# A change to a kernel

A Trainium2 kernel in raw Bass. Each change is traced through the code before it is run; then its result is given, and at the end why.

## The inputs

From the reference program:

~~~python
D_MODEL = 1024
BATCH = 1
SEQ = 1024
DEPTH = 1
HEAD_DIM = 64
N_Q_HEADS = 8
N_KV_HEADS = 2
ATTN_WIDTH = N_Q_HEADS * HEAD_DIM
KV_WIDTH = N_KV_HEADS * HEAD_DIM
CONV_WIDTH = D_MODEL - ATTN_WIDTH
MIX_WIDTH = ATTN_WIDTH + CONV_WIDTH
CONV_KERNEL = 31
WINDOW = 128
BLOCK = 128
ROPE_THETA = 10000.0
EPS = 1e-6
IN_WIDTH = ATTN_WIDTH + 2 * KV_WIDTH + ATTN_WIDTH + 2 * CONV_WIDTH + CONV_WIDTH
kernel_name = "hybrid_swa_sink_conformer_adaln"
_drawn_inputs = setup_inputs
def setup_inputs(seed: int = 0) -> dict:
    key = jax.random.key(seed)
    ks = jax.random.split(key, 16)
    f32 = jnp.float32
    n = lambda k, shape, s: jax.random.normal(k, shape, f32) * s
    return {
        "x": n(ks[0], (BATCH, SEQ, D_MODEL), 1.0),
        "c": n(ks[1], (BATCH, D_MODEL), 1.0),
        "w_ada": n(ks[2], (DEPTH, D_MODEL, 3 * D_MODEL), 0.5 * D_MODEL ** -0.5),
        "b_ada": n(ks[3], (DEPTH, 3 * D_MODEL), 0.02),
        "norm_w": 1.0 + n(ks[4], (DEPTH, D_MODEL), 0.02),
        "w_in": n(ks[5], (DEPTH, D_MODEL, IN_WIDTH), D_MODEL ** -0.5),
        "q_norm_w": 1.0 + n(ks[6], (DEPTH, HEAD_DIM), 0.02),
        "k_norm_w": 1.0 + n(ks[7], (DEPTH, HEAD_DIM), 0.02),
        "sinks": n(ks[8], (DEPTH, N_Q_HEADS), 0.5),
        "conv_w": n(ks[9], (DEPTH, CONV_KERNEL, CONV_WIDTH), CONV_KERNEL ** -0.5),
        "conv_b": n(ks[10], (DEPTH, CONV_WIDTH), 0.02),
        "ln_w": 1.0 + n(ks[11], (DEPTH, CONV_WIDTH), 0.02),
        "ln_b": n(ks[12], (DEPTH, CONV_WIDTH), 0.02),
        "w_out": n(ks[13], (DEPTH, MIX_WIDTH, D_MODEL), MIX_WIDTH ** -0.5),
    }
def setup_inputs(seed=0):
    import zlib
    import numpy as np
    out = dict(_drawn_inputs(seed))
    spreads = {}
    factors = {'b_ada': 7.04,
     'norm_w': 8.0,
     'q_norm_w': 8.0,
     'k_norm_w': 8.0,
     'sinks': 64.0,
     'conv_b': 26.486,
     'ln_w': 39.335,
     'ln_b': 40.595}
    for name, (base, spread) in spreads.items():
        noise = np.random.default_rng([zlib.crc32(name.encode()), seed]).standard_normal(out[name].shape)
        drawn = base * np.exp(spread * noise) if base else spread * noise
        out[name] = __import__('jax').numpy.asarray(drawn.astype(out[name].dtype))
    for name, factor in factors.items():
        out[name] = (out[name] * factor).astype(out[name].dtype)
    return out
~~~

## The kernel

This version passes the check below. Parts that the changes do not touch are left out, as marked.

~~~python
from contextlib import ExitStack
import numpy as np
import concourse.bass as bass
from concourse import mybir
F32 = mybir.dt.float32
F32R = mybir.dt.float32r
U8 = mybir.dt.uint8
ALU = mybir.AluOpType
ACT = mybir.ActivationFunctionType
AX = mybir.AxisListType
P = 128
D = 1024
S = 1024
HALF = 512
KT = D // P
NT = S // P
DH = 64
NH = 8
NKV = 2
GRP = NH // NKV
TAPS = 31
PAD = TAPS - 1
# ... lines 23 to 28 left out
def build(nc, x, c, w_ada, b_ada, norm_w, w_in, q_norm_w, k_norm_w, sinks,
          conv_w, conv_b, ln_w, ln_b, w_out, rope_rows, out):
    base = 16512
    def at(name, shape, dtype, offset):
        return nc.alloc_sbuf_tensor_at(name, [P] + shape, dtype, offset=base + offset)
    H_AT, W_AT, RAW_AT, XG_AT, C_AT, S_AT = 0, 65536, 131072, 143360, 176128, 201216
    Z_AT = W_AT
# ... lines 36 to 43 stand in the diff
    vrows = at("vrows", [P], F32, Z_AT)
    cwrows = at("cwrows", [512], F32, Z_AT + 512)
    h32 = at("h32", [2, HALF], F32, Z_AT + 2560)
    junk = at("junk", [D], F32, Z_AT + 6656)
    ada_acc = at("ada_acc", [2, 2, 2 * P], F32, Z_AT + 10752)
    gdiag = at("gdiag", [NT, P], F32, Z_AT + 8192)
    raw = at("raw", [3, 1024], F32, RAW_AT)
    xs = at("xs", [NT, D], F32, XG_AT)
    att = at("att", [NCT, S], F32, XG_AT)
    gb = at("gb", [NCT, S], F32, XG_AT + 16384)
    gacc = at("gacc", [D], F32, XG_AT + 16384)
    sel1 = at("sel1", [NH, P], F32, XG_AT + 16384 + 12288)
    xr = at("xr", [NT, D], F32, XG_AT)
    z = at("z", [NCT, ZW], F32, C_AT)
    cacc = at("cacc", [2, S], F32, C_AT + 4 * 4 * ZW)
    slab = at("slab", [3, KT, 2, P], F32, C_AT)
    lnbuf = at("lnbuf", [2, ZW], F32, C_AT + 2 * 4 * ZW)
    v = at("v", [5, P], F32, S_AT)
    qT = at("qT", [GRP, P], F32, S_AT + 2560)
    kT = at("kT", [2, P], F32, S_AT + 4608)
    ropr = at("ropr", [P], F32, S_AT + 5632)
    tab = at("tab", [2, 2, NKV, DH], F32, S_AT + 6144)
    gbc = at("gbc", [D], F32, S_AT)
    obuf = at("obuf", [2, HALF], F32, S_AT + 4096)
    spot = [S_AT + 8192]
    def small(name, shape, dtype=F32):
        t = at(name, shape, dtype, spot[0])
# ... lines 71 to 79 left out
    snk = small("snk", [NH])
    nsnk = small("nsnk", [NH])
# ... lines 82 to 87 left out
    rsq = small("rsq", [10])
# ... lines 89 to 92 left out
    nmx = small("nmx", [2, NH])
    sdiff = small("sdiff", [NH])
    esink = small("esink", [NH])
    psum_p = small("psum_p", [NH])
    rden = small("rden", [NH])
# ... lines 98 to 100 left out
    with ExitStack() as ctx:
        def psum(name, shape):
            return ctx.enter_context(nc.psum_tensor(name, [P] + shape, F32))
        def sem(name):
            return ctx.enter_context(nc.semaphore(name))
        pm = psum("pm", [3, HALF])
        ps = psum("ps", [2, HALF])
        tr = psum("tr", [2, HALF])
        pv = psum("pv", [HALF])
        s_vec, s_cw, s_bc = sem("s_vec"), sem("s_cw"), sem("s_bc")
        s_x = [sem(f"s_x{t}") for t in range(NT)]
        s_slab = [sem(f"s_slab{i}") for i in range(3)]
        s_raw = [sem(f"s_raw{i}") for i in range(3)]
        s_rope = sem("s_rope")
# ... lines 115 to 122 stand in the diff
        p_mean, p_var, p_bc, p_out = sem("p_mean"), sem("p_var"), sem("p_bc"), sem("p_out")
        a_cols, a_ssx, a_h32, a_hi, a_tanh = sem("a_cols"), sem("a_ssx"), sem("a_h32"), sem("a_hi"), sem("a_tanh")
        a_v, a_pt, a_exp, a_qT, a_sel = sem("a_v"), sem("a_pt"), sem("a_exp"), sem("a_qT"), sem("a_sel")
        a_pn, a_att, a_yhi, a_gbc, a_sq, a_ty = sem("a_pn"), sem("a_att"), sem("a_yhi"), sem("a_gbc"), sem("a_sq"), sem("a_ty")
        a_link = sem("a_link")
        d_cact, d_xn, d_ada, d_ab, d_hhi, d_hlo = sem("d_cact"), sem("d_xn"), sem("d_ada"), sem("d_ab"), sem("d_hhi"), sem("d_hlo")
        d_glu, d_conv, d_gp, d_gcol, d_ss, d_qn = sem("d_glu"), sem("d_conv"), sem("d_gp"), sem("d_gcol"), sem("d_ss"), sem("d_qn")
        d_cp, d_nmx, d_rden, d_gate, d_ya = sem("d_cp"), sem("d_nmx"), sem("d_rden"), sem("d_gate"), sem("d_ya")
        d_gdiag, d_s23, d_dm, d_var, d_ldiag, d_e, d_v, d_yb, d_o, d_link = (
            sem("d_gdiag"), sem("d_s23"), sem("d_dm"), sem("d_var"), sem("d_ldiag"), sem("d_e"), sem("d_v"),
            sem("d_yb"), sem("d_o"), sem("d_link"))
# ... lines 134 to 140 left out
        pieces = [(0, 0), (1, 0), (0, 1), (1, 1)] + [(u, p) for u in range(2, len(units)) for p in range(2)]
        raws = [("w", i) for i in range(10)] + [("g", i) for i in range(KT)] + [("w", i) for i in range(10, len(pieces))]
        raw_at = {key: r for r, key in enumerate(raws)}
        def transfers(u, p):
            src, c0 = units[u]
            if src is w_in:
                return 4 if GA0 <= c0 < A0 else 1
            return 2 if p == 0 else 1
        raw_due = []
        total = [0, 0, 0]
# ... lines 151 to 158 stand in the diff
        block = ctx.enter_context(nc.Block())
        @block.sync
        def _(sp):
            k0 = 0
            for vec, n in ((c, 8), (norm_w, 8), (b_ada, 24), (conv_b, 4), (ln_w, 4), (ln_b, 4)):
# ... lines 164 to 167 left out
            def load_raw(r):
                kind, i = raws[r]
                if r >= 3:
                    was, n = raws[r - 3]
                    sp.wait_ge(g_lo if was == "w" else d_gp, n + 1)
# ... lines 173 to 176 left out
                u, p = pieces[i]
                src, c0 = units[u]
                if src is w_out and p == 0:
                    for g in range(NKV):
                        sp.dma_start(raw[g * DH:(g + 1) * DH, r % 3, :].rearrange("p (k n) -> p k n", k=4),
                                     src[0, g * 256:(g + 1) * 256, c0:c0 + U].rearrange("(k p) n -> p k n", p=DH)
                                     ).then_inc(s_raw[r % 3], 16)
                    return
                if transfers(u, p) == 4:
                    for j in range(2):
                        for g in range(NKV):
                            first = GA0 + (4 * g + 2 * ((c0 - GA0) // U) + j) * DH
                            sp.dma_start(dst.rearrange("p (k j g d) -> p k j g d", k=4, j=2, g=NKV)[:, :, j, g, :],
# ... lines 190 to 205 left out
            sp.dma_start(cwrows[0:TAPS, :], conv_w[0]).then_inc(s_cw, 16)
# ... lines 207 to 210 left out
            sp.dma_start(wqk[:, 0, :], q_norm_w.to_broadcast([P, DH])).then_inc(s_bc, 16)
            sp.dma_start(wqk[:, 1, :], k_norm_w.to_broadcast([P, DH])).then_inc(s_bc, 16)
            sp.dma_start(snk[:, :], sinks.to_broadcast([P, NH])).then_inc(s_bc, 16)
# ... lines 214 to 231 left out
            while r < len(raws):
                load_raw(r)
                r += 1
                if raws[r - 1] == ("w", 27):
                    for t in range(4):
                        sp.wait_ge(g_ylo, 4)
                        sp.dma_start(xr[:, t, :], x[0, t * P:(t + 1) * P, :]).then_inc(s_xr[t], 16)
            for t in range(4, NT):
                sp.wait_ge(g_ylo, t + 1)
                sp.dma_start(xr[:, t, :], x[0, t * P:(t + 1) * P, :]).then_inc(s_xr[t], 16)
            for i in range(2 * NT):
                sp.wait_ge(g_fin, i + 1)
# ... lines 244 to 248 left out
        def _(gp):
            linked = [0]
            def link(ins):
                linked[0] += 1
                ins.then_inc(g_link, 1)
                gp.wait_ge(g_link, linked[0])
# ... lines 255 to 267 left out
            def w_lo(i):
                gp.wait_ge(a_hi, i + 1)
                slot, ks = whalf(i)
                gp.tensor_tensor(wts[:, slot, 1, ks, :],
                                 raw[:, raw_at["w", i] % 3, :].rearrange("p (k n) -> p k n", k=4),
                                 wts[:, slot, 0, ks, :].bitcast(F32), ALU.subtract).then_inc(g_lo, 1)
# ... lines 274 to 282 left out
            def tables(t):
                gp.wait_ge(s_rope, 16 * (t + 1))
                if t >= 2:
                    gp.wait_ge(g_rope, t - 1)
                cc = ropr[:, 0:DH].unsqueeze(1).to_broadcast([P, NKV, DH])
                gp.tensor_tensor(tab[:, t % 2, 0, :, :], cc, wqk[:, :, :], ALU.mult)
                for lo, other in ((0, 32), (32, 0)):
                    ss = ropr[:, DH + lo:DH + lo + 32].unsqueeze(1).to_broadcast([P, NKV, 32])
                    last = gp.tensor_tensor(tab[:, t % 2, 1, :, lo:lo + 32], ss, wqk[:, :, other:other + 32], ALU.mult)
                last.then_inc(g_tab, 1)
            def rms_qk(t):
                gp.wait_ge(d_ss, t + 1)
                if t:
                    gp.wait_ge(d_qn, t)
                link(gp.tensor_scalar(tiny[:, 0:10], ssq[:, :], 1.0 / DH, EPS, ALU.mult, ALU.add))
                gp.tensor_tensor(rsq[:, :], tiny[:, 0:10], mhalf[:, :], ALU.pow).then_inc(g_rs, 1)
            def rope(t):
                gp.wait_ge(d_qn, t + 1)
# ... lines 301 to 304 left out
                for i, part, grp, n in ((0, q, NKV, GRP), (1, k, 1, NKV)):
                    src = qk[:, part].rearrange("p (g j d) -> p g j d", g=grp, d=DH)
                    r1 = rot1[:, part].rearrange("p (j g d) -> p g j d", g=grp, d=DH)
                    r2 = rot2[:, part].rearrange("p (j g d) -> p g j d", g=grp, d=DH)
                    co = tab[:, t % 2, 0, i, :].unsqueeze(1).unsqueeze(1).to_broadcast([P, grp, n, DH])
                    gp.tensor_tensor(r1, src, co, ALU.mult)
                    for lo, other in ((0, 32), (32, 0)):
                        si = tab[:, t % 2, 1, i, lo:lo + 32].unsqueeze(1).unsqueeze(1).to_broadcast([P, grp, n, 32])
                        last = gp.tensor_tensor(r2[:, :, :, lo:lo + 32], src[:, :, :, other:other + 32], si, ALU.mult)
                link(last)
                gp.tensor_tensor(rot1[:, :], rot1[:, :], rot2[:, :], ALU.add).then_inc(g_rope, 1)
# ... lines 316 to 351 stand in the diff
                    gp.affine_select(out=sel0[:, :, :], in_=sel0[:, :, :], compare_op=ALU.is_ge, fill=FILL,
# ... lines 353 to 367 stand in the diff
                gp.wait_ge(a_yhi, k + 1)
                gp.tensor_tensor(h[:, 1, k, :], src, h[:, 0, k, :].bitcast(F32), ALU.subtract).then_inc(g_ylo, 1)
            gp.wait_ge(d_conv, 4 * TAPS)
            gp.tensor_tensor(lnbuf[:, 0, 0:S], cacc[:, 0, :], cacc[:, 1, :], ALU.add).then_inc(g_s01, 1)
            for j in range(NCT):
                y_lo(j, att[:, j, :])
            for i in range(26, 30):
                w_lo(i)
            gp.wait_ge(d_var, 1)
            link(gp.tensor_scalar(tiny[:, 0:8], ssx[:, :], 1.0 / 512, EPS, ALU.mult, ALU.add))
# ... lines 378 to 380 left out
            for i in range(2 * NT):
# ... lines 382 to 385 left out
                gp.tensor_tensor(xr[:, t, sl], xr[:, t, sl], obuf[:, i % 2, :], ALU.add).then_inc(g_fin, 1)
        @block.tensor
        def _(pe):
# ... lines 389 to 435 left out
            for k in range(KT):
# ... lines 437 to 440 left out
                if k % 4 == 0:
                    pe.wait_ge(g_lo, 2 if k == 0 else 4)
# ... lines 443 to 461 left out
            def bank(i):
                return pm[:, (i - 6) % 3, :]
            def wait_bank(i):
# ... lines 465 to 470 left out
                    pe.wait_ge(d_glu, 4)
                elif j < 16:
                    pair, part = (j - 8) // 4, (j - 8) % 4
                    if part < 2:
                        pe.wait_ge(a_tanh, 4 + 2 * pair + part + 1)
# ... lines 476 to 482 stand in the diff
            for pair in range(2):
                for slot in (2, 0):
                    if pair == 0:
                        pe.wait_ge(g_lo, split_done(2 if slot == 2 else 3))
                    for half in range(2):
                        wait_bank(use)
                        for k in range(KT):
                            last = channel_step(bank(use), slot, pair * P, half, k)
# ... lines 491 to 494 left out
            for i in range(KT):
                last = pe.matmul(tr[:, 0, i:i + 1], gacc[:, i * P:(i + 1) * P], ones[:, 0:1], start=True, stop=True)
            last.then_inc(p_gcol, 1)
            def transpose_qk(b):
                pe.wait_ge(g_rope, b + 1)
# ... lines 500 to 503 left out
                if b >= 2:
                    pe.wait_ge(a_pt, 2 * (b - 1))
                for j in range(GRP):
                    pe.transpose(tr[:, 0, j * P:(j + 1) * P], rot1[:, j * P:(j + 1) * P], ident[:, :])
                pe.transpose(tr[:, 1, 0:P], rot1[:, 512:640], ident[:, :]).then_inc(p_T, 1)
            def scores(b, jj):
                pe.wait_ge(a_qT, b + 1)
                if b == 0 and jj == 0:
                    pe.wait_ge(d_glu, 2)
                    pe.wait_ge(a_tanh, 3)
                if 2 * b + jj:
                    pe.wait_ge(a_sel, 2 * b + jj)
                if 2 * (b - 1) + jj > 0:
                    pe.wait_ge(d_cp, 2 * (b - 1) + jj)
                for jh in range(2):
                    for g in range(NKV):
                        lhs = qT[g * DH:(g + 1) * DH, 2 * jj + jh, :]
                        if b:
                            o, rhs = ps[:, g, jh * 256:(jh + 1) * 256], kT[g * DH:(g + 1) * DH, :, :]
                        else:
                            o, rhs = ps[:, g, jh * 256:jh * 256 + P], kT[g * DH:(g + 1) * DH, 0, :]
                        last = pe.matmul(o, lhs, rhs, start=True, stop=True)
                last.then_inc(p_S, 1)
            def transpose_p(b):
                pe.wait_ge(a_pn, b + 1)
                pe.wait_ge(a_qT, min(b + 2, NT))
                if b:
                    pe.wait_ge(a_pt, 2 * b)
                s = sel1 if b % 2 else sel0
                for g in range(NKV):
                    for j in range(GRP):
                        last = pe.transpose(tr[:, g, j * P:(j + 1) * P], s[:, (j // 2) * 4 + g * 2 + j % 2, :], ident[:, :])
                    last.then_inc(p_PT, 1)
            def times_v(b, g):
                pe.wait_ge(g_mask, 2 * b + g + 1)
                pe.wait_ge(a_v, b + 1)
                if b:
                    pe.wait_ge(a_att, b)
# ... lines 542 to 575 stand in the diff
                        if part == 0:
                            o = bank(i).rearrange("p (s n) -> p s n", s=2)
                            w_hi, w_lo = wts[:, 2:4, 0, k, :], wts[:, 2:4, 1, k, :]
                        else:
                            o = bank(i)[:, 0:256]
                            w_hi, w_lo = wts[:, 1, 0, k, :], wts[:, 1, 1, k, :]
                        x_hi, x_lo = h[:, 0, k, ts], h[:, 1, k, ts]
                        pe.matmul(o, x_hi, w_hi, start=(k == 0), stop=False)
                        pe.matmul(o, x_hi, w_lo, start=False, stop=False)
                        last = pe.matmul(o, x_lo, w_hi, start=False, stop=(k == KT - 1))
                    last.then_inc(p_main, 1)
            def gate_row():
                pe.wait_ge(d_gdiag, 1)
                pe.wait_ge(a_pt, 2 * NT)
                for half in range(2):
                    last = pe.matmul(tr[:, half, :], ones[:, :], gdiag[:, 4 * half:4 * half + 4, :], start=True, stop=True)
                last.then_inc(p_gbc, 1)
            for m in range(2 * NCT):
                n = NT + m
                for half in range(2):
                    i = 32 + 2 * m + half
                    for k in range(KT):
                        attention_step(n, half * KT + k)
                        if m == 5 and half == 0 and k == 0:
# ... lines 600 to 607 stand in the diff
            pe.wait_ge(d_s23, 1)
            pe.wait_ge(d_cp, 14)
            for half in range(2):
                sl = slice(half * HALF, (half + 1) * HALF)
                for i in range(2):
                    last = pe.matmul(ps[:, half, :], ones[:, :], lnbuf[:, i, sl], start=(i == 0), stop=(i == 1))
            last.then_inc(p_mean, 1)
            obanks = [tr[:, 0, :], tr[:, 1, :], pm[:, 0, :], pm[:, 1, :], pm[:, 2, :]]
            def out_step(i, k):
# ... lines 617 to 619 left out
                w = [wts[:, 0:4:3, part, k, :] if n == 0 else wts[:, 1:3, part, k, :] for part in range(2)]
# ... lines 621 to 623 left out
            pe.wait_ge(g_lo, split_done(12))
            for i in range(5):
# ... lines 626 to 629 left out
                for k in range(NCT):
                    if i == 0:
                        pe.wait_ge(g_ylo, k + 1)
# ... lines 633 to 648 left out
            for i in range(2 * NT):
                if i >= 5:
                    pe.wait_ge(d_o, i - 4)
                if i == NT:
                    pe.wait_ge(g_lo, split_done(14))
                for k in range(NCT if i < 5 else 0, KT):
                    if i == 0:
                        pe.wait_ge(g_ylo, k + 1)
# ... lines 657 to 659 left out
        def _(act):
            linked = [0]
            def link(ins):
                linked[0] += 1
                ins.then_inc(a_link, 1)
                act.wait_ge(a_link, linked[0])
            act.wait_ge(p_rows, 1)
            act.activation(cols[:, :], pv[:, 0:52], ACT.Copy).then_inc(a_cols, 1)
# ... lines 668 to 674 left out
            def w_hi(i):
                u, _ = pieces[i]
                r = raw_at["w", i]
                act.wait_ge(s_raw[r % 3], raw_due[r])
                if free[u]:
                    act.wait_ge(p_main, free[u])
                slot, ks = whalf(i)
                act.activation(wts[:, slot, 0, ks, :], raw[:, r % 3, :].rearrange("p (k n) -> p k n", k=4),
                               ACT.Copy).then_inc(a_hi, 1)
# ... lines 684 to 716 left out
            w_hi(4)
            w_hi(5)
            tanh_g(0, 1, ps[:, 1, :], 4)
            tanh_g(1, 1, pm[:, 0, :], 6)
            for i in range(6, 10):
                w_hi(i)
# ... lines 723 to 725 left out
            for i in range(10, 14):
                w_hi(i)
            def bank(i):
                return pm[:, (i - 6) % 3, :]
            def squares_v(t):
                act.wait_ge(p_main, 16 + 2 * t + 2)
                if t:
                    act.wait_ge(g_rope, t)
                    act.wait_ge(d_ss, t)
                if t >= 5:
# ... lines 736 to 757 stand in the diff
                    act.wait_ge(p_S, 2 * b)
                act.activation(qT[:, :, :], tr[:, 0, :].rearrange("p (j n) -> p j n", j=GRP), ACT.Copy)
                act.activation(kT[:, b % 2, :], tr[:, 1, 0:P], ACT.Copy).then_inc(a_qT, 1)
            def copy_scores(b, jj):
                s = sel1 if b % 2 else sel0
                act.wait_ge(p_S, 2 * b + jj + 1)
                if b >= 2 and jj == 0:
                    act.wait_ge(p_PT, 2 * (b - 2) + 2)
                src = ps[:, :, :].rearrange("p g (j s n) -> p (g j) s n", j=2, s=2)[:, :, b % 2, :]
                act.activation(s[:, 4 * jj:4 * jj + 4, :], src, ACT.Copy).then_inc(a_sel, 1)
            def normalize(b):
                s = sel1 if b % 2 else sel0
                act.wait_ge(d_rden, b + 1)
                for i in range(NH):
                    last = act.activation(s[:, i, :], s[:, i, :], ACT.Copy, scale=rden[:, i:i + 1])
                last.then_inc(a_pn, 1)
            def copy_att(b):
                act.wait_ge(p_PV, 2 * b + 2)
                act.activation(att[:, :, b * P:(b + 1) * P], pv[:, :].rearrange("p (j n) -> p j n", j=GRP),
                               ACT.Copy).then_inc(a_att, 1)
            def tanh_gate(m, half):
                i = 32 + 2 * m + half
                act.wait_ge(p_main, i + 1)
# ... lines 781 to 786 stand in the diff
                else:
                    if m > NCT:
                        act.wait_ge(d_ya, 2 * (m - NCT - 1) + half + 1)
                    dst = obuf[:, half, :]
# ... lines 791 to 825 stand in the diff
                if n == 13:
                    act.wait_ge(p_gbc, 1)
                    act.wait_ge(p_PV, 16)
# ... lines 829 to 835 stand in the diff
            act.wait_ge(p_main, 48)
            for j in range(NCT):
                act.wait_ge(d_ya, 2 * j + 2)
                y_hi(j, att[:, j, :])
            conv_out = [cacc[:, 0, :], cacc[:, 1, :], z[:, 0, 0:S], z[:, 1, 0:S]]
# ... lines 841 to 847 left out
            for i in range(26, 30):
                w_hi(i)
# ... lines 850 to 858 left out
        def _(dve):
            linked = [0]
            def link(ins):
                linked[0] += 1
                ins.then_inc(d_link, 1)
                dve.wait_ge(d_link, linked[0])
            dve.wait_ge(a_cols, 2)
            link(dve.scalar_tensor_tensor(out=cact[:, :], in0=cact[:, :], scalar=1.0, in1=cols[:, C_C:C_C + KT],
                                          op0=ALU.add, op1=ALU.mult))
            dve.tensor_scalar(cact[:, :], cact[:, :], 0.5, None, ALU.mult).then_inc(d_cact, 1)
# ... lines 869 to 872 left out
            def normalize_x(t):
                dve.tensor_scalar(xs[:, t, :], xs[:, t, :], rsx[:, t:t + 1], None, ALU.mult).then_inc(d_xn, 1)
            def ada_sums(k):
# ... lines 876 to 880 left out
                for i in range(3):
                    for ch in range(2):
# ... lines 883 to 887 left out
                        else:
                            dve.wait_ge(d_ada, 6 * k + 2 * i + ch - 1)
                            ins = dve.scalar_tensor_tensor(out=acc, in0=src, scalar=cact[:, ct:ct + 1], in1=acc,
                                                           op0=ALU.mult, op1=ALU.add)
                        ins.then_inc(d_ada, 1)
            def ada_finish(k):
                dve.wait_ge(p_ada, k + 1)
                b = pv if k % 2 == 0 else ps[:, 1, :]
                dve.scalar_tensor_tensor(out=modA[:, k:k + 1], in0=b[:, 1:2], scalar=bs1[:, k:k + 1],
                                         in1=cols[:, C_NW + k:C_NW + k + 1], op0=ALU.add, op1=ALU.mult).then_inc(d_ab, 1)
                dve.tensor_tensor(modB[:, k:k + 1], b[:, 0:1], cols[:, C_SH + k:C_SH + k + 1], ALU.add).then_inc(d_ab, 1)
# ... lines 899 to 925 left out
            def glu(i, half, src, use, n_tanh):
# ... lines 927 to 929 left out
                dve.scalar_tensor_tensor(out=z[:, i, sl], in0=z[:, i, sl], scalar=1.0, in1=src,
                                         op0=ALU.add, op1=ALU.mult).then_inc(d_glu, 1)
            done = [0]
            def conv(n):
                for s in range(done[0], done[0] + n):
                    g, j = s // TAPS, s % TAPS
                    if j == 0:
                        dve.wait_ge(d_link, linked[0])
                        dve.wait_ge(d_glu, 4 * g + 4)
                        if g == 1:
                            dve.wait_ge(d_conv, 2 * TAPS)
                    for e in range(2):
                        i = 2 * g + e
                        acc = cacc[:, e, :] if g == 0 else z[:, e, 0:S]
                        src = z[:, i, j:j + S]
                        if j == 0:
                            ins = dve.tensor_scalar(acc, src, cw[:, i, 0:1], cols[:, C_CB + i:C_CB + i + 1],
                                                    ALU.mult, ALU.add)
                        else:
                            dve.wait_ge(d_conv, 2 * s + e - 1)
                            ins = dve.scalar_tensor_tensor(out=acc, in0=src, scalar=cw[:, i, j:j + 1], in1=acc,
                                                           op0=ALU.mult, op1=ALU.add)
                        ins.then_inc(d_conv, 1)
                done[0] += n
# ... lines 954 to 958 left out
            def gate_sum(i):
                r = raw_at["g", i]
                dve.wait_ge(s_raw[r % 3], raw_due[r])
                if i == 0:
                    dve.wait_ge(p_xT, 16)
                    ins = dve.tensor_scalar(gacc[:, :], raw[:, r % 3, :], cact[:, i:i + 1], None, ALU.mult)
                else:
                    dve.wait_ge(d_gp, i)
                    ins = dve.scalar_tensor_tensor(out=gacc[:, :], in0=raw[:, r % 3, :], scalar=cact[:, i:i + 1],
                                                   in1=gacc[:, :], op0=ALU.mult, op1=ALU.add)
                ins.then_inc(d_gp, 1)
            conv(2)
            for i in range(4):
                gate_sum(i)
                conv(1)
            glu(2, 0, pm[:, (10 - 6) % 3, :], 10, 5)
            conv(1)
            gate_sum(4)
            glu(2, 1, pm[:, (11 - 6) % 3, :], 11, 6)
            for i in range(5, 8):
                conv(1)
                gate_sum(i)
            conv(2)
            glu(3, 0, pm[:, (14 - 6) % 3, :], 14, 7)
            conv(2)
            glu(3, 1, pm[:, (15 - 6) % 3, :], 15, 8)
            dve.wait_ge(p_gcol, 1)
            dve.tensor_tensor(gcol[:, :], tr[:, 0, 0:KT], cols[:, C_GT:C_GT + KT], ALU.add).then_inc(d_gcol, 1)
            def bank(i):
                return pm[:, (i - 6) % 3, :]
            def sum_squares(t):
                dve.wait_ge(a_v, t + 1)
                if t:
                    dve.wait_ge(g_rs, t)
# ... lines 993 to 1006 stand in the diff
                src = ps[:, :, :].rearrange("p g (j s n) -> p (g j) s n", j=2, s=2)[:, :, 1 - b % 2, :]
                dve.copy_predicated(s[:, 4 * jj:4 * jj + 4, :], later[:, :].unsqueeze(1).to_broadcast([P, 4, P]),
                                    src).then_inc(d_cp, 1)
            def row_max(b):
                s = sel1 if b % 2 else sel0
                if b == 0:
# ... lines 1013 to 1028 stand in the diff
                sl = slice(half * HALF, (half + 1) * HALF)
                dve.wait_ge(a_tanh, 8 + 2 * m + half + 1)
                dst = gb[:, m, sl] if m < NCT else obuf[:, half, :]
                dve.scalar_tensor_tensor(out=dst, in0=dst, scalar=1.0, in1=bank(i), op0=ALU.add,
                                         op1=ALU.mult).then_inc(d_gate, 1)
                if m >= NCT:
                    j = m - NCT
                    dve.wait_ge(d_gate, 2 * m + half + 1)
                    dve.wait_ge(a_att, NT)
                    dve.tensor_tensor(att[:, j, sl], att[:, j, sl], obuf[:, half, :], ALU.mult).then_inc(d_ya, 1)
            plan = [3, 3, 1, 1, 1, 1, 1, 1, 1, 1, 1, 1, 3, 3, 0, 0]
            rest = 2 * TAPS - done[0]
# ... lines 1041 to 1064 stand in the diff
                    dve.wait_ge(g_rope, NT)
                    dve.wait_ge(p_T, NT)
# ... lines 1067 to 1073 stand in the diff
            dve.tensor_tensor(lnbuf[:, 1, 0:S], conv_out[2], conv_out[3], ALU.add).then_inc(d_s23, 1)
            dve.wait_ge(p_mean, 1)
            for ct in range(NCT):
                dve.scalar_tensor_tensor(out=conv_out[ct], in0=ps[:, :, :].rearrange("p a n -> p (a n)"),
                                         scalar=-1.0 / 512, in1=conv_out[ct], op0=ALU.mult, op1=ALU.add).then_inc(d_dm, 1)
# ... lines 1079 to 1081 left out
            dve.tensor_tensor(lnbuf[:, 0, 0:S].rearrange("p (t n) -> p t n", t=NT),
                              ident[:, :].unsqueeze(1).to_broadcast([P, NT, P]),
                              rsx[:, :].unsqueeze(2).to_broadcast([P, NT, P]), ALU.mult).then_inc(d_ldiag, 1)
            dve.wait_ge(p_bc, 1)
            for ct in range(NCT):
                e = conv_out[ct]
                dve.wait_ge(a_sq, ct + 1)
                dve.tensor_tensor(e, e, ps[:, :, :].rearrange("p a n -> p (a n)"), ALU.mult).then_inc(d_e, 1)
                dve.wait_ge(a_ty, ct + 1)
                link(dve.tensor_scalar(e, e, lnc[:, 2, ct:ct + 1], lnc[:, 3, ct:ct + 1], ALU.mult, ALU.add))
                link(dve.scalar_tensor_tensor(out=lnbuf[:, 1, 0:S], in0=lnbuf[:, 1, 0:S], scalar=1.0, in1=e,
                                              op0=ALU.add, op1=ALU.mult))
                dve.tensor_tensor(gb[:, ct, :], gb[:, ct, :], lnbuf[:, 1, 0:S], ALU.mult).then_inc(d_yb, 1)
            obanks = [tr[:, 0, :], tr[:, 1, :], pm[:, 0, :], pm[:, 1, :], pm[:, 2, :]]
            for i in range(2 * NT):
                n = i // NT
                dve.wait_ge(p_out, i + 1)
                if i >= 2:
                    dve.wait_ge(g_fin, i - 1)
                dve.tensor_tensor(obuf[:, i % 2, :], obanks[i % 5], gbc[:, n * HALF:(n + 1) * HALF],
                                  ALU.mult).then_inc(d_o, 1)
# ... lines 1103 to 1119 left out
~~~

## The check

Each version is built for the chip and then run in the instruction-level simulator with its race detector on. The run must end, and the outputs must be finite and agree with the reference within bounds. A version can fail by a data race, a semaphore race, a deadlock, NaN or inf, wrong values, a read of memory that it has not written, or a refusal by the build. The simulator fills memory that was never written with NaN and refuses most reads of bytes that still belong to an earlier tile.

## Change 1, to the kernel above

~~~diff
--- before.py
+++ after.py
@@ -36,8 +36,8 @@
     h = at("h", [2, KT, S], F32R, H_AT)
     wts = at("wts", [4, 2, KT, U], F32R, W_AT)
     sel0 = at("sel0", [NH, P], F32, Z_AT)
-    pcur = at("pcur", [GRP, P], F32, Z_AT + 4096)
-    pprev = at("pprev", [GRP, P], F32, Z_AT + 6144)
+    pcur = [at("pcur0", [GRP, P], F32, Z_AT + 4096), at("pcur1", [GRP, P], F32, XG_AT + 24576)]
+    pprev = [at("pprev0", [GRP, P], F32, Z_AT + 6144), at("pprev1", [GRP, P], F32, XG_AT + 26624)]
     qk = at("qk", [10 * DH], F32, Z_AT + 8192)
     rot1 = at("rot1", [10 * DH], F32, Z_AT + 10752)
     rot2 = at("rot2", [10 * DH], F32, Z_AT + 13312)
@@ -115,8 +115,8 @@
         s_xr = [sem(f"s_xr{t}") for t in range(NT)]
         s_out = sem("s_out")
         g_const, g_rsx, g_lo, g_tab = sem("g_const"), sem("g_rsx"), sem("g_lo"), sem("g_tab")
-        g_sd, g_rs, g_mask, g_rope = sem("g_sd"), sem("g_rs"), sem("g_mask"), sem("g_rope")
-        g_den, g_blk0, g_ylo, g_fin, g_link = sem("g_den"), sem("g_blk0"), sem("g_ylo"), sem("g_fin"), sem("g_link")
+        g_rs, g_mask, g_rope = sem("g_rs"), sem("g_mask"), sem("g_rope")
+        g_blk0, g_ylo, g_fin, g_link = sem("g_blk0"), sem("g_ylo"), sem("g_fin"), sem("g_link")
         g_s01, g_rstd = sem("g_s01"), sem("g_rstd")
         p_rows, p_xT, p_ada, p_main = sem("p_rows"), sem("p_xT"), sem("p_ada"), sem("p_main")
         p_gcol, p_gbc, p_T, p_S, p_PT, p_PV = sem("p_gcol"), sem("p_gbc"), sem("p_T"), sem("p_S"), sem("p_PT"), sem("p_PV")
@@ -151,8 +151,8 @@
         for r, (kind, i) in enumerate(raws):
             total[r % 3] += 16 * (transfers(*pieces[i]) if kind == "w" else 1)
             raw_due.append(total[r % 3])
-        def split_done(u):
-            return max(i for i, (w, _) in enumerate(pieces) if w == u) + 1
+        def split_done(u, p=1):
+            return pieces.index((u, p)) + 1
         def whalf(i):
             u, p = pieces[i]
             return slots[u], slice(4 * p, 4 * p + 4)
@@ -316,36 +316,22 @@
             def masks(b, g):
                 gp.wait_ge(a_pt, 2 * b + g + 1)
                 if b:
-                    gp.affine_select(out=pprev[:, :, :], in_=pcur[:, :, :], compare_op=ALU.is_gt, fill=0.0,
+                    gp.affine_select(out=pprev[g][:, :, :], in_=pcur[g][:, :, :], compare_op=ALU.is_gt, fill=0.0,
                                      base=0, pattern=[[0, GRP], [-1, P]], channel_multiplier=1).then_inc(g_link, 1)
                     linked[0] += 1
                     gp.wait_ge(g_link, linked[0])
-                gp.affine_select(out=pcur[:, :, :], in_=pcur[:, :, :], compare_op=ALU.is_ge, fill=0.0,
+                gp.affine_select(out=pcur[g][:, :, :], in_=pcur[g][:, :, :], compare_op=ALU.is_ge, fill=0.0,
                                  base=0, pattern=[[0, GRP], [1, P]], channel_multiplier=-1).then_inc(g_mask, 1)
-            def sink_diff(b):
-                gp.wait_ge(d_nmx, b + 1)
-                if b:
-                    gp.wait_ge(a_exp, b)
-                gp.tensor_tensor(sdiff[:, :], nmx[:, b % 2, :], snk[:, :], ALU.add).then_inc(g_sd, 1)
-            def denominator(b):
-                gp.wait_ge(a_exp, b + 1)
-                gp.tensor_tensor(psum_p[:, :], psum_p[:, :], esink[:, :], ALU.add).then_inc(g_den, 1)
             tables(0)
             for i in range(10, 14):
                 w_lo(i)
             for n in range(12):
-                b2, b3, b4, t = n - 2, n - 3, n - 4, n - 1
-                if 0 <= b3 < NT:
-                    sink_diff(b3)
+                b2, b4, t = n - 2, n - 4, n - 1
+                if 0 <= b4 < NT:
+                    masks(b4, 0)
+                    masks(b4, 1)
                 if 0 <= t < NT:
                     rms_qk(t)
-                if 0 <= b4 < NT:
-                    masks(b4, 0)
-                if 0 <= b4 < NT:
-                    masks(b4, 1)
-                if 0 <= b3 < NT:
-                    denominator(b3)
-                if 0 <= t < NT:
                     rope(t)
                 if b2 == 0:
                     gp.wait_ge(a_sel, 2)
@@ -353,15 +339,9 @@
                                      base=0, pattern=[[0, NH], [-1, P]], channel_multiplier=1).then_inc(g_blk0, 1)
                 if n + 1 < NT:
                     tables(n + 1)
-                if n == 7:
-                    for i in range(14, 18):
-                        w_lo(i)
-                if n == 8:
-                    w_lo(18)
-                    w_lo(19)
-                if n == 10:
-                    w_lo(20)
-                    w_lo(21)
+                if 7 <= n < 11:
+                    w_lo(2 * n)
+                    w_lo(2 * n + 1)
             for i in range(22, 26):
                 w_lo(i)
             def y_lo(k, src):
@@ -476,7 +456,7 @@
                     else:
                         pe.wait_ge(d_glu, 4 + 2 * pair + part - 1)
                 elif j < 32:
-                    pe.wait_ge(d_qn, (j - 16) // 2 + 1)
+                    pe.wait_ge(a_v, (j - 16) // 2 + 1)
                 else:
                     pe.wait_ge(d_gate, j - 31)
             use = 8
@@ -542,34 +522,34 @@
                 else:
                     pe.wait_ge(d_glu, 3)
                 o = pv[g * DH:(g + 1) * DH, :]
-                last = pe.matmul(o, v[:, b % 5, g * DH:(g + 1) * DH], pcur[:, :, :], start=True, stop=(b == 0))
+                last = pe.matmul(o, v[:, b % 5, g * DH:(g + 1) * DH], pcur[g][:, :, :], start=True, stop=(b == 0))
                 if b:
-                    last = pe.matmul(o, v[:, (b - 1) % 5, g * DH:(g + 1) * DH], pprev[:, :, :], start=False, stop=True)
+                    last = pe.matmul(o, v[:, (b - 1) % 5, g * DH:(g + 1) * DH], pprev[g][:, :, :], start=False, stop=True)
                 last.then_inc(p_PV, 1)
             def attention_step(n, s):
                 new, old = n - 2, n - 4
                 if 0 <= old < NT:
                     if s == 0:
                         transpose_p(old)
+                    if s == 4:
+                        times_v(old, 0)
                     if s == 6:
-                        times_v(old, 0)
-                    if s == 15:
                         times_v(old, 1)
                 if 0 <= new < NT:
-                    if s == 9:
+                    if s == 5:
                         transpose_qk(new)
+                    if s == 8:
+                        scores(new, 0)
                     if s == 12:
-                        scores(new, 0)
-                    if s == 15:
                         scores(new, 1)
             pe.wait_ge(g_lo, split_done(5))
             for t in range(NT):
                 ts = slice(t * P, (t + 1) * P)
                 for part in range(2):
                     i = 16 + 2 * t + part
-                    if t == 0 and part == 1:
-                        pe.wait_ge(g_lo, split_done(6))
                     for k in range(KT):
+                        if t == 0 and part == 1 and k % 4 == 0:
+                            pe.wait_ge(g_lo, split_done(6, k // 4))
                         attention_step(t, part * KT + k)
                         if k == 0:
                             wait_bank(i)
@@ -600,8 +580,8 @@
                             gate_row()
                         if k == 0:
                             wait_bank(i)
-                            if half == 0 and m % 2 == 0:
-                                pe.wait_ge(g_lo, split_done(7 + m // 2))
+                        if half == 0 and m % 2 == 0 and k % 4 == 0:
+                            pe.wait_ge(g_lo, split_done(7 + m // 2, k // 4))
                         last = channel_step(bank(i), (1 + m // 2) % 3, (m % 2) * P, half, k)
                     last.then_inc(p_main, 1)
             pe.wait_ge(g_s01, 1)
@@ -736,22 +716,25 @@
                     act.wait_ge(p_PV, 2 * (t - 4) + 2)
                 act.activation(rot2[:, 0:512], bank(16 + 2 * t), ACT.Square)
                 act.activation(rot2[:, 512:640], bank(17 + 2 * t)[:, 0:P], ACT.Square)
+                act.activation(qk[:, 0:512], bank(16 + 2 * t), ACT.Copy)
+                act.activation(qk[:, 512:640], bank(17 + 2 * t)[:, 0:P], ACT.Copy)
                 act.activation(v[:, t % 5, :], bank(17 + 2 * t)[:, P:2 * P], ACT.Copy, scale=0.5).then_inc(a_v, 1)
             def copy_pt(b, g):
                 act.wait_ge(p_PT, 2 * b + g + 1)
-                if 2 * b + g:
-                    act.wait_ge(p_PV, 2 * b + g)
-                act.activation(pcur[:, :, :], tr[:, g, :].rearrange("p (j n) -> p j n", j=GRP), ACT.Copy).then_inc(a_pt, 1)
-            def exps(b):
+                if b:
+                    act.wait_ge(p_PV, 2 * b + g - 1)
+                act.activation(pcur[g][:, :, :], tr[:, g, :].rearrange("p (j n) -> p j n", j=GRP), ACT.Copy).then_inc(a_pt, 1)
+            def exps(b, part):
                 s = sel1 if b % 2 else sel0
-                act.wait_ge(d_nmx, b + 1)
-                act.wait_ge(g_sd, b + 1)
-                if b:
-                    act.wait_ge(d_rden, b)
-                for i in range(NH):
+                if part == 0:
+                    act.wait_ge(d_nmx, b + 1)
+                    if b:
+                        act.wait_ge(d_rden, b)
+                for i in range(4 * part, 4 * part + 4):
                     act.activation(s[:, i, :], s[:, i, :], ACT.Exp, bias=nmx[:, b % 2, i:i + 1],
                                    accum_out=psum_p[:, i:i + 1])
-                act.activation(esink[:, :], sdiff[:, :], ACT.Exp).then_inc(a_exp, 1)
+                if part == 1:
+                    act.activation(esink[:, :], sdiff[:, :], ACT.Exp).then_inc(a_exp, 1)
             def copy_qk(b):
                 act.wait_ge(p_T, b + 1)
                 if b:
@@ -781,6 +764,8 @@
                 if m < NCT:
                     if m == 0:
                         act.wait_ge(d_gcol, 1)
+                    if m == 2:
+                        act.wait_ge(p_PV, 16)
                     if m == 3:
                         act.wait_ge(p_PT, 16)
                     dst = gb[:, m, half * HALF:(half + 1) * HALF]
@@ -791,35 +776,32 @@
                 act.activation(dst, bank(i), ACT.Tanh, scale=0.5).then_inc(a_tanh, 1)
             for n in range(16):
                 t, b2, b3, b4 = n - 1, n - 2, n - 3, n - 4
+                if 0 <= b4 < NT:
+                    copy_pt(b4, 0)
+                    copy_pt(b4, 1)
                 if n > 8:
-                    tanh_gate(n - 9, 0)
                     tanh_gate(n - 9, 1)
                 if 0 <= t < NT:
                     squares_v(t)
-                if 0 <= b4 < NT:
-                    copy_pt(b4, 0)
                 if 0 <= b3 < NT:
-                    exps(b3)
-                if 0 <= b4 < NT:
-                    copy_pt(b4, 1)
+                    exps(b3, 0)
                 if 0 <= b2 < NT:
                     copy_qk(b2)
+                if 0 <= b3 < NT:
+                    exps(b3, 1)
+                if 0 <= b2 < NT:
                     copy_scores(b2, 0)
+                if 0 <= b4 < NT:
+                    copy_att(b4)
                 if 0 <= b3 < NT:
                     normalize(b3)
                 if 0 <= b2 < NT:
                     copy_scores(b2, 1)
-                if 0 <= b4 < NT:
-                    copy_att(b4)
-                if n == 7:
-                    for i in range(14, 18):
-                        w_hi(i)
-                if n == 8:
-                    w_hi(18)
-                    w_hi(19)
-                if n == 10:
-                    w_hi(20)
-                    w_hi(21)
+                if n >= 8:
+                    tanh_gate(n - 8, 0)
+                if 7 <= n < 11:
+                    w_hi(2 * n)
+                    w_hi(2 * n + 1)
                 if n == 12:
                     w_hi(22)
                     w_hi(23)
@@ -829,7 +811,6 @@
                     act.activation(gbc[:, :].rearrange("p (a n) -> p a n", a=2), tr[:, :, :], ACT.Copy).then_inc(a_gbc, 1)
                     w_hi(24)
                     w_hi(25)
-            tanh_gate(7, 0)
             tanh_gate(7, 1)
             def y_hi(k, src):
                 act.activation(h[:, 0, k, :], src, ACT.Copy).then_inc(a_yhi, 1)
@@ -993,14 +974,9 @@
                 dve.tensor_reduce(ssq[:, :], rot2[:, :].rearrange("p (h d) -> p h d", d=DH), AX.X, ALU.add).then_inc(d_ss, 1)
             def normalize_qk(t):
                 dve.wait_ge(g_rs, t + 1)
-                if t:
-                    dve.wait_ge(g_rope, t)
-                dve.tensor_tensor(qk[:, 0:512].rearrange("p (h d) -> p h d", d=DH),
-                                  bank(16 + 2 * t).rearrange("p (h d) -> p h d", d=DH),
-                                  rsq[:, 0:NH].unsqueeze(2).to_broadcast([P, NH, DH]), ALU.mult)
-                dve.tensor_tensor(qk[:, 512:640].rearrange("p (h d) -> p h d", d=DH),
-                                  bank(17 + 2 * t)[:, 0:P].rearrange("p (h d) -> p h d", d=DH),
-                                  rsq[:, NH:NH + NKV].unsqueeze(2).to_broadcast([P, NKV, DH]), ALU.mult).then_inc(d_qn, 1)
+                heads = qk[:, :].rearrange("p (h d) -> p h d", d=DH)
+                dve.tensor_tensor(heads, heads, rsq[:, :].unsqueeze(2).to_broadcast([P, NH + NKV, DH]),
+                                  ALU.mult).then_inc(d_qn, 1)
             def previous_keys(b, jj):
                 s = sel1 if b % 2 else sel0
                 dve.wait_ge(a_sel, 2 * b + jj + 1)
@@ -1013,16 +989,18 @@
                     dve.wait_ge(g_blk0, 1)
                 else:
                     dve.wait_ge(d_cp, 2 * b)
-                if b >= 2:
-                    dve.wait_ge(a_exp, b - 1)
+                if b:
+                    dve.wait_ge(a_exp, b)
                 link(dve.tensor_reduce(nmx[:, b % 2, :], s[:, :, :], AX.X, ALU.max, negate=True))
-                m = nmx[:, b % 2, :].rearrange("p (jj g jh) -> p jj g jh", jj=2, g=2)
-                dve.tensor_tensor(m, m, nsnk_v, ALU.min).then_inc(d_nmx, 1)
-            nsnk_v = nsnk[:, :].rearrange("p (g jj jh) -> p jj g jh", g=2, jj=2)
+                m = nmx[:, b % 2, :].rearrange("p (jj g jh) -> p jj g jh", jj=2, g=NKV)
+                link(dve.tensor_tensor(m, m, nsnk[:, :].rearrange("p (g jj jh) -> p jj g jh", g=NKV, jj=2), ALU.min))
+                dve.tensor_tensor(sdiff[:, :].rearrange("p (jj g jh) -> p jj g jh", jj=2, g=NKV), m,
+                                  snk[:, :].rearrange("p (g jj jh) -> p jj g jh", g=NKV, jj=2), ALU.add).then_inc(d_nmx, 1)
             def denominators(b):
-                dve.wait_ge(g_den, b + 1)
+                dve.wait_ge(a_exp, b + 1)
                 if b:
                     dve.wait_ge(a_pn, b)
+                link(dve.tensor_tensor(psum_p[:, :], psum_p[:, :], esink[:, :], ALU.add))
                 dve.reciprocal(rden[:, :], psum_p[:, :]).then_inc(d_rden, 1)
             def gate(m, half):
                 i = 32 + 2 * m + half
@@ -1041,24 +1019,23 @@
             for n in range(16):
                 t, b2, b3 = n - 1, n - 2, n - 3
                 if n > 8:
-                    gate(n - 9, 0)
                     gate(n - 9, 1)
                 if 0 <= t < NT:
                     conv(min(1, 2 * TAPS - done[0]))
                     sum_squares(t)
                     conv(min(1, 2 * TAPS - done[0]))
                     normalize_qk(t)
-                if 0 <= b2 < NT:
-                    conv(min(1, 2 * TAPS - done[0]))
-                    if b2:
-                        previous_keys(b2, 0)
                 if 0 <= b3 < NT:
                     denominators(b3)
                 if 0 <= b2 < NT:
+                    if b2:
+                        previous_keys(b2, 0)
                     conv(min(1, 2 * TAPS - done[0]))
                     if b2:
                         previous_keys(b2, 1)
                     row_max(b2)
+                if n >= 8:
+                    gate(n - 8, 0)
                 conv(min(plan[n], 2 * TAPS - done[0]))
                 if n == 12:
                     dve.wait_ge(p_PT, 16)
@@ -1067,7 +1044,6 @@
                     dve.tensor_tensor(gdiag[:, :, :], ident[:, :].unsqueeze(1).to_broadcast([P, KT, P]),
                                       gcol[:, :].unsqueeze(2).to_broadcast([P, KT, P]), ALU.mult).then_inc(d_gdiag, 1)
             conv(2 * TAPS - done[0])
-            gate(7, 0)
             gate(7, 1)
             conv_out = [cacc[:, 0, :], cacc[:, 1, :], z[:, 0, 0:S], z[:, 1, 0:S]]
             dve.wait_ge(d_conv, 4 * TAPS)
~~~

### Trace

1. The hunks in order.
 - Buffers: `pcur` and `pprev` become two-entry lists. The second entries sit at `XG_AT + 24576` and `XG_AT + 26624`.
 - Semaphores: `g_sd` and `g_den` are gone.
 - `split_done` takes a piece index.
 - GpSimd: `masks` indexes by g. `sink_diff` and `denominator` are removed. Masks come first in the round, and `w_lo` runs in pairs for n = 7..10.
 - PE: `wait_bank` uses `a_v` for j in 16..31. `times_v` reads `pcur[g]`, `pprev[g]`. The attention steps move to s = 0, 4, 5, 6, 8, 12. `g_lo` waits are per half unit.
 - ACT: `qk` is copied out in `squares_v`. `copy_pt` waits `2*b+g-1`. `exps` is split. `tanh_gate` gains an m == 2 wait. Rounds are reordered, and `tanh_gate(n - 8, 0)` starts at n = 8.
 - DVE: `normalize_qk` works in place. `sdiff` and the `psum_p` add move here. Gates with half 0 run one round earlier.

2. Placement of the new tiles. `gb` starts at `XG_AT + 16384` with 4096 bytes per row, so row 2 covers 24576..28672. `pcur1` (2048 bytes) is the first half of `gb[:, 2]` and `pprev1` the second half. `sel1` at 28672 is not touched, and `gacc` ends at 20480. `xs[:, 6]` also covers these bytes, but its transposes on PE precede the attention transposes whose `p_PT` ACT waits for. The remaining overlap is `tanh_gate(2, half)`, which writes `gb[:, 2]`. The new `if m == 2: act.wait_ge(p_PV, 16)` guards exactly that against the last read of `pcur1`/`pprev1`.

3. Reuse of the pair. `copy_pt(1, 0)` waits `p_PV` 1 and `copy_pt(1, 1)` waits 2: `times_v(0, 0)` and `times_v(0, 1)`. For b = 7 the values are 13 and 14, the reads of b = 6. `pprev[g]` is rewritten by GpSimd after `a_pt`, which follows that same wait. No race here.

4. `qk`. ACT writes it in `squares_v(t)` after `g_rope` t, so `rope(t-1)` has finished reading. DVE reads it in `normalize_qk(t)` after `sum_squares` waited `a_v` t+1, whose increment is on an ACTIVATE behind both copies. GpSimd reads after `d_qn`. DVE no longer reads the banks 16..31, so `wait_bank` on `a_v` covers the only reader. Both copies read PSUM and write fp32 SBUF, legal for ACT.

5. `sdiff` and `psum_p`. `row_max(b)` waits `a_exp` b, so `exps(b-1)` has finished with `sdiff` before it is rewritten. The negated max and the min are both linked before their readers. `exps(b, 1)` comes after `d_nmx`, whose increment is now on the `sdiff` write. `denominators(b)` waits `a_exp` b+1, and the add is linked before `reciprocal`. `exps(b, 0)` waits `d_rden` b before new accumulator output. How `snk` arrival reaches DVE is in lines left out, although `nsnk`, which DVE already read, carries the same sinks.

6. `tr` between transposes. PE at round n runs `transpose_p(n-4)`, then `transpose_qk(n-2)`, which waits `a_pt` 2*(n-3): both copies of n-4. The next `transpose_p` waits `a_qT` n-1, matching `copy_qk(n-2)`. The banks are free in time.

7. A middle round, n = 6. ACT needs `p_PT` 5 and 6 for `copy_pt(2, ·)`; PE needs `a_pn` 3, given by `normalize(2)` at ACT round 5. GpSimd masks 2 and PE `times_v(2, ·)` at s = 4, 6 follow. `copy_qk(4)` needs `p_T` 5, PE s = 5 after `g_rope` 5 from GpSimd round 5. `exps(3, 1)` gives `a_exp` 4, letting DVE do `denominators(3)` and later `row_max(4)`. `copy_att(2)` needs `p_PV` 6, which PE gives at s = 6. This round closes.

8. Weights. `pieces.index((7, 0)) + 1` is 15, supplied at n = 7 by ACT and GpSimd; PE wants it at n = 8. Unit 8 is pieces 16, 17, made at n = 8 and wanted at n = 10. The values of `free` are left out, so nothing is concluded about them beyond the order.

9. The last attention rounds, against the new wait. Does anything that ACT must still issue stand behind `p_PV` 16? At ACT n = 10, `b4` is 6: `copy_pt(6, 0)` and `copy_pt(6, 1)` raise `a_pt` to 14, and `copy_att(6)` passes at `p_PV` 14. Then `normalize(7)` gives `a_pn` 8. Then `if n >= 8: tanh_gate(n - 8, 0)` calls `tanh_gate(2, 0)`. Its first wait is `p_main` 37, the product i = 36 at PE round n = 10. That needs `wait_bank(36)`, `d_gate` 2, which is gates (0,0) and (0,1) from DVE rounds 8 and 9; reachable. Its second wait is `p_PV` 16.

10. Who raises `p_PV` to 15 and 16? Only `times_v(7, 0)` and `times_v(7, 1)`, at PE round n = 11 (old = 7), s = 4 and 6. Their first line is `pe.wait_ge(g_mask, 2 * b + g + 1)`: 15 and 16. `g_mask` 15 comes from `masks(7, 0)`, which begins `gp.wait_ge(a_pt, 2 * b + g + 1)`: 15. `a_pt` 15 is incremented by `copy_pt(7, 0)`, issued by ACT when `b4` is 7, at n = 11. ACT is one in-order stream and is held inside round 10, so that copy is never issued.

11. Can another path meet the count? `p_PV` gets one increment per `times_v`, eight b times two g, 16 in total, so 16 means the very last one. PE can run `transpose_p(7)` because `a_pn` is 8, raising `p_PT` to 16, but then stops at s = 4 with `g_mask` at 14. GpSimd stops in `masks(7, 0)`. DVE stops in `gate(2, 0)`, waiting for `a_tanh` 13. The cycle is ACT → `p_PV` → PE → `g_mask` → GpSimd → `a_pt` → ACT.

12. For comparison, the m == 3 wait on `p_PT` 16 falls in `tanh_gate(3, 0)` at n = 11, after `copy_pt(7, 1)` in the same round, so it would be satisfied. Only the m == 2 wait sits a round before its supplier. In the removed order, `tanh_gate(2, 0)` ran at n = 11 and had no such wait.

13. Weighing. The data accesses examined up to ACT round 10 are ordered, including the in-place `qk` and the second mask tiles. The wait in step 9 cannot be met on any schedule, since the missing copy lies later in the waiting engine's own stream. The forecast is a hang with `p_PV` stuck at 14.

Verdict before the run: it deadlocks (chance of passing: 3 in 100).

### Result

The version deadlocked.

~~~text
DeadlockException: Deadlock detected!
simulate(): machine quiescent with 27 timeline(s) still parked — deadlock:
  core 0 I-2210: parked on SemWait { wait: SyncWait { sync_type: semaphore, id: 132, ant_name: Some("g_mask"), wait_mode: sem_ge_imm, wait_value: Some(15), wait_reg: None }, receive_overhead_ns: 12 }
  core 0 I-238: parked on SemWait { wait: SyncWait { sync_type: semaphore, id: 129, ant_name: Some("g_lo"), wait_mode: sem_ge_imm, wait_value: Some(21), wait_reg: None }, receive_overhead_ns: 0 }
  core 0 I-3434: parked on SemWait { wait: SyncWait { sync_type: semaphore, id: 149, ant_name: Some("p_PV"), wait_mode: sem_ge_imm, wait_value: Some(16), wait_reg: None }, receive_overhead_ns: 8 }
  core 0 I-4180: parked on SemWait { wait: SyncWait { sync_type: semaphore, id: 158, ant_name: Some("a_tanh"), wait_mode: sem_ge_imm, wait_value: Some(13), wait_reg: None }, receive_overhead_ns: 7 }
[cut]
~~~

## Trying a fix

Steps 9 to 11 found it: `p_PV` 16 is ACT's, `g_mask` 15 PE's, `a_tanh` 13 DVE's. The unmet `g_lo` 21 puts GpSimd earlier, at `w_lo(20)`; its line is cut. `tanh_gate(2, 0)` must follow `copy_pt(7, ·)`; the row it overwrites is still live.

~~~diff
--- before.py
+++ after.py
@@ -780,4 +780,6 @@
                     copy_pt(b4, 0)
                     copy_pt(b4, 1)
+                if n == 11:
+                    tanh_gate(2, 0)
                 if n > 8:
                     tanh_gate(n - 9, 1)
@@ -798,5 +800,5 @@
                 if 0 <= b2 < NT:
                     copy_scores(b2, 1)
-                if n >= 8:
+                if n >= 8 and n != 10:
                     tanh_gate(n - 8, 0)
                 if 7 <= n < 11:
~~~

ACT now issues `copy_pt(7, ·)` and round 10's `w_hi` calls before waiting for `p_PV` 16. PE reaches `times_v(7, 1)` at s = 6, before product 39 needs `gate(2, 0)` at s = 8; DVE simply waits in `gate(2, 0)`. The order and count of `a_tanh` stay unchanged. Rounds after 10 have not run yet, and the left-out `free` values and `snk` preparation could hide a second fault, but the printed waits close. Chance of passing: 85 in 100.

The patched version passed the check.

The run confirms that no wait is left open and that the values hold in the simulator; the patched version was not run on a chip. It cures the fault and keeps the `p_PV` wait. Only the early issue of `tanh_gate(2, 0)` is given up. DVE still meets `gate(2, 0)` in round 10, ahead of `conv(plan[10])`; by the printed waits it could move to round 11 too. The forecast's "product 39" link rests on left-out lines of `wait_bank`. Its sentence "Rounds after 10 have not run yet" is false for PE: the failed run had parked PE on `g_mask` 15 inside round 11, while ACT, DVE and GpSimd were still in round 10.

## Why change 1 failed

An engine's stream cannot pass a wait that is met only through its own later instruction; this follows from the code's in-order streams. Before the change `pcur` and `pprev` lay only at `Z_AT + 4096` and `Z_AT + 6144`, off `gb[:, 2]`, so the gate needed no such wait. A chip would hang too (not run); the Trainium skill's "Debugging Trainium Hangs" lists unsatisfiable semaphore waits as a cause.

The trace in hindsight. The forecast of a deadlock was right. Steps 9 and 10 decided it: the gate is in ACT round 10, and the copy it depends on comes in round 11.

Step 11 is false in "GpSimd stops in `masks(7, 0)`". In round 10 GpSimd first meets `w_lo(20)`, which waits `a_hi` 21, and `w_hi(20)` stands behind the blocked gate. The cycle as it first closes therefore runs through `a_hi`; the `a_pt` link would close it too.

Step 2 is incomplete where it calls `tanh_gate(2, half)` the remaining overlap: `xr[:, 6]` lies on the same bytes, but its load waits `g_ylo` 7, which comes long after the attention rounds, so the omission does not bear on the result.

Step 9's `d_gate` 2 rests on left-out lines of `wait_bank`. Steps 2 and 5 lean on unprinted transposes and on the `snk` arrival. The pass of the patched version gives those simulator support.

To carry over. When an instruction gains a wait, or is moved earlier in its engine's stream together with one, find the increment that brings the semaphore to the awaited count. Then check that nothing this increment needs, directly or through other engines, is issued later by the waiting engine.
